# A change to a kernel

A Trainium2 kernel in raw Bass. Each change is traced through the code before it is run; then its result is given, and at the end why.

## The inputs

From the reference program:

~~~python
D_MODEL = 1024
BATCH = 1
SEQ = 512
DEPTH = 2
DEC_BATCH = 1
DEC_SEQ = 32
PAST_LEN = 256
CHUNK = 64
Q_BLOCK = 128
HEAD_DIM = 64
ROPE_THETA = 10000.0
NORM_EPS = 1e-6
NEG_INF = -1e30
POOL_WINDOWS = (2, 4, 8, 16)
POOL_GROUPS = len(POOL_WINDOWS)
POOL_DIM = D_MODEL // 2
POOL_GROUP_DIM = POOL_DIM // POOL_GROUPS
POOL_HIST = max(POOL_WINDOWS) - 1
DSA_HEADS = (D_MODEL // 2) // HEAD_DIM
DSA_KV_HEADS = 2
DSA_TOPK = 256
IDX_HEADS = 4
IDX_DIM = 64
SB_HEADS = (D_MODEL // 2) // HEAD_DIM
DIFF_HEADS = (D_MODEL // 2) // (2 * HEAD_DIM)
MOE_GROUPS = 4
MOE_EXPERTS_PER_GROUP = 4
MOE_EXPERTS = MOE_GROUPS * MOE_EXPERTS_PER_GROUP
MOE_TOPK_INNER = 2
MOE_HIDDEN = D_MODEL // 2
N_EVEN = (DEPTH + 1) // 2
N_ODD = DEPTH // 2
EVEN_WIDTHS = (POOL_DIM, DSA_HEADS * HEAD_DIM, DSA_KV_HEADS * HEAD_DIM, DSA_KV_HEADS * HEAD_DIM,
               IDX_HEADS * IDX_DIM, IDX_DIM, IDX_HEADS)
EVEN_IN = sum(EVEN_WIDTHS)
EVEN_MIX = POOL_DIM + DSA_HEADS * HEAD_DIM
~~~

The reference program's inputs, by name, type and shape:

~~~text
x_prompt: float32 [1, 512, 1024]
x_sample: float32 [1, 32, 1024]
cache_pool: float32 [1, 1, 15, 512]
cache_dsa_k: float32 [1, 1, 256, 2, 64]
cache_dsa_v: float32 [1, 1, 256, 2, 64]
cache_idx_k: float32 [1, 1, 256, 64]
cache_sb_k: float32 [1, 1, 256, 8, 64]
cache_sb_v: float32 [1, 1, 256, 8, 64]
cache_diff_k: float32 [1, 1, 256, 4, 2, 64]
cache_diff_v: float32 [1, 1, 256, 4, 128]
norm_mix: float32 [2, 1024]
norm_ffn: float32 [2, 1024]
norm_final: float32 [1024]
w_in_even: float32 [1, 1024, 1604]
w_pool: float32 [1, 4, 128, 128]
pool_scale: float32 [1, 512]
w_out_even: float32 [1, 1024, 1024]
w_in_odd: float32 [1, 1024, 3072]
diff_lambda: float32 [1, 4, 64]
diff_subln: float32 [1, 128]
w_out_odd: float32 [1, 1024, 1024]
moe_w_group: float32 [2, 1024, 4]
moe_b_group: float32 [2, 4]
moe_w_expert: float32 [2, 4, 1024, 4]
moe_b_expert: float32 [2, 4, 4]
moe_w1: float32 [2, 16, 1024, 512]
moe_w3: float32 [2, 16, 1024, 512]
moe_w2: float32 [2, 16, 512, 1024]
~~~

## The kernel

This version passes the check below. Parts that the changes do not touch are left out, as marked.

~~~python
import concourse.bass as bass
from concourse import mybir
from contextlib import ExitStack
F32 = mybir.dt.float32
U32 = mybir.dt.uint32
I32 = mybir.dt.int32
ALU = mybir.AluOpType
ACT = mybir.ActivationFunctionType
AX_X = mybir.AxisListType.X
P = 128
DM = 1024
KC = DM // P
SEQ, DEC, PAST = 512, 32, 256
NT = 5
ROWS = [P] * 4 + [DEC]
NTOK = SEQ + DEC
NKEY = SEQ + PAST + DEC
HD = 64
CHUNK = 64
HIST = 15
WINDOWS = (2, 4, 8, 16)
UEXT = HIST + SEQ + HIST + DEC
USAM = HIST + SEQ + HIST
PROMPT_SEL, SAMPLE_SEL = 128, 72
KIW = 68
NE = 16
FH = 512
CAP = 96
EPS = 1e-6
NEG = -1e30
TAKEN = -3e38
LAM_INIT = 0.8 - 0.6 * 0.7408182206817179
C_COS, C_SIN, C_ID, C_CHUNK, C_CAUSAL, C_RCNT, C_IOTA, C_TOKEN = 0, 160, 320, 448, 960, 1472, 1536, 1632
C_N = 1637
S_U, S_Q, S_KV = 0, 1, 2
SB_K, SB_V, SB_Q = 0, 1, 2
DF_K, DF_V, DF_Q = 4, 0, 1
OUT_EVEN, OUT_ODD = (0, 4), (2, 4)
W1, W3, W2 = (1, 3), (2, 5), (0, 4)
def tok(t):
    return slice(P * t, P * t + ROWS[t])
def keys_at(t):
    return (0, P * (t + 1), P * t) if t < 4 else (SEQ, PAST + DEC, SEQ + PAST)
def key_blocks(t):
    return [(b, P) for b in range(t + 1)] if t < 4 else [(4, P), (5, P), (6, DEC)]
def own_block(t):
    return t if t < 4 else 6
HEADS = {"dsa": 8, "sb": 8, "diff": 4}
LAG = {"dsa": 1, "sb": 2, "diff": 2}
TURN = {"dsa": "act", "sb": "dve", "diff": "act"}
def schedule(mech):
    steps = [("P", 0)]
    for t in range(NT):
        if t + 1 < NT:
            steps.append(("P", t + 1))
        if t > 0:
            steps.append(("O", t - 1))
        steps.append(("A", t))
        if mech == "dsa" and t < 4:
            steps.append(("U", t))
    return steps + [("O", NT - 1)]
def bank_plan():
    plan = []
    def norm(n):
        for t in range(NT):
            for j in range(2):
                plan.append((("xT", n, t, j), "dve"))
# ... lines 68 to 101 left out
    def project_out(layer):
        for t in range(NT):
            for j in range(2):
                plan.append((("y", layer, t, j), "dve"))
# ... lines 106 to 125 left out
def stream_kernel(nc, x_prompt, x_sample, cache_pool, cache_dsa_k, cache_dsa_v, cache_idx_k, cache_sb_k,
# ... lines 127 to 132 left out
    NB = 6
# ... lines 134 to 140 left out
    with ctx:
        def sb(name, shape, dt=F32):
            return ctx.enter_context(nc.sbuf_tensor(name, shape, dt))
        def sem(name):
            return ctx.enter_context(nc.semaphore(name))
        h = sb("h", [P, NT, DM])
        normed = sb("normed", [P, NT * DM])
        xT = sb("xT", [P, KC, NTOK])
        slot = sb("slot", [P, 6, 4096])
        const = sb("const", [P, C_N])
# ... lines 151 to 153 left out
        xn = normed[:, :].rearrange("p (t d) -> p t d", t=NT)
        mixT = normed[:, 0:8 * NTOK].rearrange("p (f n) -> p f n", f=8)
        spare = normed[:, 8 * NTOK:NT * DM]
        cos = const[:, C_COS:C_COS + 160].rearrange("p (t e) -> p t e", t=NT)
        sin = const[:, C_SIN:C_SIN + 160].rearrange("p (t e) -> p t e", t=NT)
# ... lines 159 to 188 left out
        def area(n):
            nonlocal at
            at += n
            return arena[:, at - n:at]
# ... lines 193 to 220 left out
        vodd = values.rearrange("p (b n) -> p b n", b=7)
        hid = arena[:, 0:4 * NTOK].rearrange("p (m n) -> p m n", m=4)
        silu = arena[:, 4 * NTOK:6 * NTOK].rearrange("p (r s n) -> p r s n", r=2, s=2)
        xg = arena[:, 0:3072].rearrange("p (r d) -> p r d", r=3)
        xgT = arena[:, 3072:4608].rearrange("p (r k n) -> p r k n", r=2, k=KC)
# ... lines 226 to 243 left out
        y_rows = arena[:, 9976:9986].bitcast(U32).rearrange("p (c t) -> p c t", c=2)
        most_int = arena[:, 9988:9989].bitcast(I32)
        junk = xT[:, 0:2, :].rearrange("p k n -> p (k n)")[:, 0:DM]
        fin = normed[:, :].rearrange("p (t d) -> p t d", t=NT)
# ... lines 248 to 251 left out
        bank = ctx.enter_context(nc.psum_tensor("bank", [P, 8, 512], F32))
        x_dram = [nc.dram_tensor(f"normed_rows{l}", [NTOK, DM], F32, kind="Internal").ap() for l in range(2)]
        y_dram = [nc.dram_tensor(f"expert_rows{l}", [NE * CAP, DM], F32, kind="Internal").ap()
# ... lines 255 to 273 left out
        std_ready = sem("std_ready")
        xn_ready = sem("xn_ready")
        zeros_set = sem("zeros_set")
        rope_out = sem("rope_out")
        index_ready = sem("index_ready")
        soft_ready = sem("soft_ready")
        tail_ready = sem("tail_ready")
        expo_in = sem("expo_in")
        exp_done = sem("exp_done")
        prob_ready = sem("prob_ready")
        osq_ready = sem("osq_ready")
        ors_ready = sem("ors_ready")
        sums_ready = sem("sums_ready")
        pooled_ready = sem("pooled_ready")
        lam_dots = sem("lam_dots")
        lam_exps = sem("lam_exps")
        out_rows = sem("out_rows")
        out_vals = sem("out_vals")
        out_pool = sem("out_pool")
        out_y = sem("out_y")
        route_in = sem("route_in")
        route_exp = sem("route_exp")
        moe_g = [sem(f"moe_g{l}") for l in range(2)]
        moe_u = [sem(f"moe_u{l}") for l in range(2)]
        moe_y = [sem(f"moe_y{l}") for l in range(2)]
        silu_done = [sem(f"silu_done{l}") for l in range(2)]
        hid_done = [sem(f"hid_done{l}") for l in range(2)]
        y_added = [sem(f"y_added{l}") for l in range(2)]
        x_stored = [sem(f"x_stored{l}") for l in range(2)]
        xg_in = [[sem(f"xg_in{l}{r}") for r in range(3)] for l in range(2)]
        xg_turned = [sem(f"xg_turned{l}") for l in range(2)]
        xgT_ready = [sem(f"xgT_ready{l}") for l in range(2)]
        up_done = [sem(f"up_done{l}") for l in range(2)]
        gsilu_done = [sem(f"gsilu_done{l}") for l in range(2)]
        ghid_done = [sem(f"ghid_done{l}") for l in range(2)]
        down_done = [sem(f"down_done{l}") for l in range(2)]
        yrow_ready = [sem(f"yrow_ready{l}") for l in range(2)]
        y_stored = [[sem(f"y_stored{l}{r}") for r in range(2)] for l in range(2)]
        picked_in = [[sem(f"picked_in{l}{t}") for t in range(NT)] for l in range(2)]
        lists_in = sem("lists_in")
        mask_ready = sem("mask_ready")
        experts_done = sem("experts_done")
        fin_ready = sem("fin_ready")
        act_step = sem("act_step")
        dve_step = sem("dve_step")
        pool_step = sem("pool_step")
        block = ctx.enter_context(nc.Block())
        def crowded(eng, l):
            taken(eng, ("list", l))
            return eng.value_load(most_int[0:1, 0:1], min_val=0, max_val=NTOK) > CAP
        def filled(eng, key):
            eng.wait_ge(bank_filled, number[key] + 1)
            return bank[:, number[key] % NB, :]
        def taken(eng, key):
            eng.wait_ge(bank_read[reader[key]], rank[key])
        MECHS = ("dsa", "sb", "diff")
        tiles_before = {m: NT * i for i, m in enumerate(MECHS)}
        heads_before = {"dsa": 0, "sb": 8 * NT, "diff": 16 * NT}
        maps_before = {"dsa": 0, "sb": 8 * NT, "diff": 16 * NT}
        scores_before = maps_before
        def head_no(mech, t, hd):
            return heads_before[mech] + t * HEADS[mech] + hd
        def map_no(mech, t, hd, c):
            n = 2 if mech == "diff" else 1
            return maps_before[mech] + (t * HEADS[mech] + hd) * n + c
        def rope_no(mech, t, part):
            return (0 if mech == "dsa" else 2 * NT) + 2 * t + part
        def rows2d(ap):
            return ap.rearrange("a b s g d -> (a b s) (g d)")
        @block.sync
        def _(sp):
            sp.dma_start(h[:, 0:4, :], x_prompt[0].rearrange("(t p) d -> p t d", p=P)).then_inc(x_in, 16)
            sp.dma_start(h[0:DEC, 4, :], x_sample[0]).then_inc(x_in, 16)
            sp.dma_start(const[:, :], constants).then_inc(const_in, 16)
            for n, g in enumerate((norm_mix[0], norm_ffn[0], norm_mix[1], norm_ffn[1])):
                sp.dma_start(g_norm[:, n, :], g.rearrange("(p k) -> p k", k=KC)).then_inc(small_in, 16)
            for f in range(1):
                sp.dma_start(slot[:, S_U, :].rearrange("p (k n) -> p k n", k=KC),
                             w_in_even[0].rearrange("(p k) n -> p k n", k=KC)[:, :, 0:512])\
                  .then_inc(slot_in[S_U], 16)
            sp.dma_start(histrow[0:HIST, :], cache_pool[0, 0]).then_inc(hist_in, 16)
            sp.dma_start(slot[:, S_KV, :].rearrange("p (k n) -> p k n", k=KC),
                         w_in_even[0].rearrange("(p k) n -> p k n", k=KC)[:, :, 1024:1536])\
              .then_inc(slot_in[S_KV], 16)
            sp.dma_start(kiw, w_in_even[0].rearrange("(p k) n -> p k n", k=KC)[:, :, 1536:1536 + KIW])\
              .then_inc(kiw_in, 16)
            sp.dma_start(slot[:, S_Q, :].rearrange("p (k n) -> p k n", k=KC),
                         w_in_even[0].rearrange("(p k) n -> p k n", k=KC)[:, :, 512:1024])\
              .then_inc(slot_in[S_Q], 16)
# ... lines 363 to 387 left out
            def w_out_load(w, slots, waits):
                for j in range(2):
                    waits[j]()
                    sp.dma_start(slot[:, slots[j], :].rearrange("p (k n) -> p k n", k=4),
                                 w[0].rearrange("(k p) n -> p k n", p=P)[:, 4 * j:4 * j + 4, :])\
                      .then_inc(slot_in[slots[j]], 16)
            w_out_load(w_out_even, OUT_EVEN, (lambda: sp.wait_ge(bank_filled, number[("us",)] + 1),
                                              lambda: None))
            def w13_load(l, e, par, first=None):
                for w, s in ((moe_w1, W1), (moe_w3, W3)):
                    if first:
                        first(s[par])
                    sp.dma_start(slot[:, s[par], :].rearrange("p (k n) -> p k n", k=KC),
                                 w[l, e].rearrange("(p k) n -> p k n", k=KC)).then_inc(w13_in[l][par], 16)
            def w2_load(l, e, par, first=None):
                if first:
                    first(W2[par])
                sp.dma_start(slot[:, W2[par], :].rearrange("p (k n) -> p k n", k=4),
                             moe_w2[l, e].rearrange("(k p) n -> p k n", p=P)).then_inc(w2_in[l][par], 16)
            def experts(l, first):
                for par in range(2):
                    w13_load(l, par, par, first)
                    w2_load(l, par, par, first)
                full = crowded(sp, l)
                with sp.If(full):
                    with sp.Fori(0, NE // 2 - 1) as i:
                        for par in range(2):
                            sp.wait_ge(moe_y[l], (2 * i + par + 1) * NT)
                            w13_load(l, 2 * i + 2 + par, par)
                            w2_load(l, 2 * i + 2 + par, par)
                    sp.wait_ge(moe_y[l], NE * NT)
                with sp.Else():
                    with sp.Fori(0, NE // 2 - 1) as i:
                        for par in range(2):
                            sp.wait_ge(up_done[l], 2 * i + par + 1)
                            w13_load(l, 2 * i + 2 + par, par)
                            sp.wait_ge(down_done[l], 2 * i + par + 1)
                            w2_load(l, 2 * i + 2 + par, par)
                    sp.wait_ge(down_done[l], NE)
            def mixer_left(layer, mech, freed):
                def wait(s):
                    key = freed.get(s)
                    sp.wait_ge(bank_filled, number[key] + 1)
                    if s in (3, 5):
                        sp.wait_ge(out_read, tiles_before[mech] + NT)
                        taken(sp, (mech, "oT", NT - 1))
                return wait
# ... lines 435 to 437 left out
            def odd_load(s, c, then):
                if then:
                    sp.wait_ge(bank_filled, number[then] + 1)
                sp.dma_start(slot[:, s, :].rearrange("p (k n) -> p k n", k=KC),
                             w_in_odd[0].rearrange("(p k) n -> p k n", k=KC)[:, :, 512 * c:512 * c + 512])\
                  .then_inc(slot_in[s], 16)
# ... lines 444 to 447 left out
            def cache_load(k, v, mech):
                for b in range(2):
                    src_k, src_v = k[0, 0, P * b:P * b + P], v[0, 0, P * b:P * b + P]
                    src_k = src_k.rearrange("p g d -> p (g d)") if mech == "sb" else \
                        src_k.rearrange("p g c d -> p (g c d)")
                    sp.dma_start(crow[:, b, :], src_k).then_inc(krow_in, 16)
                    sp.dma_start(vodd[:, 4 + b, :], src_v.rearrange("p g d -> p (g d)")).then_inc(vrow_in, 16)
# ... lines 455 to 458 left out
            def after_sb():
                sp.wait_ge(bank_filled, number[("sb", "q", 4)] + 1)
            def after_diff_k():
                sp.wait_ge(out_filled, head_no("sb", 4, 7) + 1)
                cache_load(cache_diff_k, cache_diff_v, "diff")
                sp.wait_ge(bank_filled, number[("diff", "k", 4)] + 1)
# ... lines 465 to 478 left out
        def _(pe):
            turn = [0]
            def fill(key):
                i = number[key]
                assert turn[0] == i, (key, plan[turn[0]])
                turn[0] += 1
                if i >= NB:
                    taken(pe, plan[i - NB][0])
                return bank[:, i % NB, :]
            def weights(s, n=KC):
                return slot[:, s, :].rearrange("p (k n) -> p k n", k=n)
            def turn_norm(n):
                for t in range(NT):
                    pe.wait_ge(xn_ready, NT * n + t + 1)
                    r = ROWS[t]
                    src = xn[0:r, t, :].rearrange("r (p k) -> r k p", k=KC)
                    for j in range(2):
                        b = fill(("xT", n, t, j))
                        for k in range(4):
                            last = nc.tensor.transpose(b[:, P * k:P * k + r], src[:, 4 * j + k, :],
                                                       ident[0:r, 0:r])
                        last.then_inc(bank_filled, 1)
            def xT_ready(n, t):
                taken(pe, ("xT", n, t, 1))
            def project(key, t, w, n):
                b = fill(key)
                for k in range(KC):
                    last = nc.tensor.matmul(b[0:ROWS[t], 0:n], xT[:, k, tok(t)], w[:, k, 0:n],
                                            start=(k == 0), stop=(k == KC - 1))
                last.then_inc(bank_filled, 1)
            def transposes(key, srcs, r):
                b = fill(key)
                for i, s in enumerate(srcs):
                    last = nc.tensor.transpose(b[0:s.shape[1], P * i:P * i + r], s, ident[0:r, 0:r])
                last.then_inc(bank_filled, 1)
# ... lines 514 to 526 left out
            for f in range(4):
                for k in range(KC):
                    last = nc.tensor.matmul(b[:, DEC * f:DEC * f + DEC], weights(S_U)[:, k, P * f:P * f + P],
                                            xT[:, k, SEQ:NTOK], start=(k == 0), stop=(k == KC - 1))
            last.then_inc(bank_filled, 1)
            b = fill(("hist",))
# ... lines 533 to 647 left out
            def step_O(mech, t):
                tile = tiles_before[mech] + t
                pe.wait_ge(out_read, tile + 1)
                r = ROWS[t]
                transposes((mech, "oT", t), [orow[0:r, tile % 2, P * i:P * i + P] for i in range(4)], r)
            def step_U(g):
                if g == 0:
                    pe.wait_ge(wpool_in, 16)
                pe.wait_ge(pooled_ready, g + 1)
                for key, rhs, n in ((("dsa", "a", g), pooled, SEQ), (("dsa", "as", g), pooled_s, DEC)):
                    b = fill(key)
                    nc.tensor.matmul(b[:, 0:n], wpool[:, g, :], rhs,
                                     start=True, stop=True).then_inc(bank_filled, 1)
            def attention(mech):
                for kind, t in schedule(mech):
                    if kind == "P":
                        step_P(mech, t)
                    elif kind == "A":
                        step_A(mech, t)
                    elif kind == "O":
                        step_O(mech, t)
                    else:
                        step_U(t)
            def slot_count(s, mech):
                loads = {"dsa": (0, 1, 2), "out0": (0, 4), "sb": (0, 1, 2), "diff": (4, 0, 1), "out1": (2, 4)}
                n = 0
                for name, slots in loads.items():
                    n += slots.count(s)
                    if name == mech:
                        return 16 * n
# ... lines 678 to 693 left out
            def router(l):
                b = fill(("router", l))
                for t in range(NT):
                    xT_ready(2 * l + 1, t)
                    for k in range(KC):
                        last = nc.tensor.matmul(b[0:ROWS[t], 20 * t:20 * t + 20], xT[:, k, tok(t)],
                                                w_router[:, l, k, :], start=(k == 0), stop=(k == KC - 1))
                last.then_inc(bank_filled, 1)
# ... lines 702 to 724 left out
            def experts(l):
                for who in ("act", "dve"):
                    pe.wait_ge(bank_read[who], max(rank[k] for k, v in plan[0:number[("list", l)] + 1]
                                                   if v == who))
                pe.wait_ge(out_read, NT if l == 0 else 3 * NT)
                full = crowded(pe, l)
                with pe.If(full):
                    all_tokens(l)
                with pe.Else():
                    own_tokens(l)
            def turn_rows(l, e, r3, par):
                pe.wait_ge(xg_in[l][r3], 16 * (e // 3) + 16)
                if e > 0:
                    pe.wait_ge(xgT_ready[l], e)
                for k in range(KC):
                    last = nc.tensor.transpose(bank[:, k // 4, CAP * (k % 4):CAP * (k % 4) + CAP],
                                               xg[0:CAP, r3, :].rearrange("r (p k) -> r k p", k=KC)[:, k, :],
                                               ident[0:CAP, 0:CAP])
                last.then_inc(xg_turned[l], 1)
            def up(l, e, par):
                pe.wait_ge(w13_in[l][par], 32 * (e // 2) + 32)
                pe.wait_ge(xgT_ready[l], e + 1)
                if e >= 2:
                    pe.wait_ge(ghid_done[l], e - 1)
                for w, b in ((W1, 2 + 2 * par), (W3, 3 + 2 * par)):
                    for m in range(4):
                        for k in range(KC):
                            last = nc.tensor.matmul(bank[:, b, CAP * m:CAP * m + CAP],
                                                    weights(w[par])[:, k, P * m:P * m + P],
                                                    xgT[:, par, k, :], start=(k == 0), stop=(k == KC - 1))
                last.then_inc(up_done[l], 1)
            def down(l, e, par):
                pe.wait_ge(w2_in[l][par], 16 * (e // 2) + 16)
                pe.wait_ge(ghid_done[l], e + 1)
                if e >= 1:
                    pe.wait_ge(yrow_ready[l], e)
                for j in range(2):
                    for m in range(4):
                        last = nc.tensor.matmul(bank[0:CAP, 6 + j, :], ghid[:, par, m, :],
                                                weights(W2[par], 4)[:, m, 512 * j:512 * j + 512],
                                                start=(m == 0), stop=(m == 3))
                last.then_inc(down_done[l], 1)
            def own_tokens(l):
                turn_rows(l, 0, 0, 0)
                for e in range(NE):
                    if e + 1 < NE:
                        turn_rows(l, e + 1, (e + 1) % 3, (e + 1) % 2)
                    up(l, e, e % 2)
                    if e > 0:
                        down(l, e - 1, (e - 1) % 2)
                down(l, NE - 1, (NE - 1) % 2)
            def all_tokens(l):
                with pe.Fori(0, NE // 2) as i:
                    for par in range(2):
                        expert_body(l, 2 * i + par, i, par)
            def expert_body(l, n, pairs, par):
                pe.wait_ge(w13_in[l][par], 32 * pairs + 32)
                pe.wait_ge(y_added[l], NT * n + 1)
                for m in range(4):
# ... lines 784 to 786 left out
                    for w, first, done in ((W1, 4 * (m % 2), moe_g[l]), (W3, 4 * (m % 2) + 2, moe_u[l])):
                        for k in range(KC):
                            for s in range(2):
                                last = nc.tensor.matmul(bank[:, first + s, 0:NTOK // 2],
                                                        weights(w[par])[:, k, P * m:P * m + P],
                                                        xT[:, k, NTOK // 2 * s:NTOK // 2 * (s + 1)],
                                                        start=(k == 0), stop=(k == KC - 1))
                        last.then_inc(done, 1)
# ... lines 795 to 820 left out
        def _(act):
            chain = [0]
            def link(ins):
                chain[0] += 1
                ins.then_inc(act_step, 1)
                act.wait_ge(act_step, chain[0])
            def copy_out(key, dst, src):
                return nc.scalar.copy(dst, src)
            def read(ins):
                ins.then_inc(bank_read["act"], 1)
            def norm(n):
                if n == 0:
                    act.wait_ge(zeros_set, 1)
                    act.wait_ge(x_in, 32)
                for t in range(NT):
                    if n in (1, 3):
                        taken(act, ("y", n // 2, t, 1))
                    if n in (2, 4) and t == 0:
                        act.wait_ge(experts_done, n // 2)
                    if n in (1, 3) and t == 0:
                        pass
                    r = ROWS[t]
                    nc.scalar.activation(junk[0:r, :], h[0:r, t, :], ACT.Square,
                                         accum_out=ssq[0:r, n, t:t + 1]).then_inc(squared, 1)
                    act.wait_ge(squared, NT * n + t + 1)
                act.wait_ge(mean_ready, n + 1)
                nc.scalar.activation(std[:, n, :], mean[:, n, :], ACT.Sqrt).then_inc(std_ready, 1)
# ... lines 848 to 944 left out
            def head_key(n):
                m, t, hd = heads[n]
                return (m, "pT", t, hd)
            def step_O(mech, t):
                r = ROWS[t]
                src = filled(act, (mech, "oT", t))[:, :].rearrange("p (f n) -> p f n", f=4)[:, :, 0:r]
                f = 0 if mech == "sb" else 4
                if mech == "diff":
                    if t == 0:
                        act.wait_ge(lam_exps, 2)
                    read(nc.scalar.activation(mixT[:, f:f + 4, tok(t)], src, ACT.Copy, scale=gain_out))
                else:
                    read(nc.scalar.copy(mixT[:, f:f + 4, tok(t)], src))
            def step_U(g):
                for key, lo_, hi_ in ((("dsa", "a", g), 0, SEQ), (("dsa", "as", g), SEQ, NTOK)):
                    b = filled(act, key)
                    read(nc.scalar.activation(mixT[:, g, lo_:hi_], b[:, 0:hi_ - lo_], ACT.Copy,
                                              scale=scale_pool[:, g:g + 1]))
            def attention(mech):
                for kind, t in schedule(mech):
                    if kind == "P":
                        step_P(mech, t)
                    elif kind == "A":
                        step_A(mech, t)
                    elif kind == "O":
                        step_O(mech, t)
                    else:
                        step_U(t)
            def router(l):
                act.wait_ge(route_in, l + 1)
                nc.scalar.activation(r_exp, r_arg, ACT.Exp).then_inc(route_exp, 1)
            def all_tokens(l):
                with act.Fori(0, NE // 2) as i:
                    for par in range(2):
                        n = 2 * i + par
                        for m in range(4):
                            act.wait_ge(moe_g[l], 4 * n + (m + 1))
                            if m >= 2:
                                act.wait_ge(hid_done[l], 4 * n + (m - 1))
                            nc.scalar.activation(silu[:, m % 2, :, :],
                                                 bank[:, 4 * (m % 2):4 * (m % 2) + 2, 0:NTOK // 2],
                                                 ACT.Silu).then_inc(silu_done[l], 1)
            def own_silu(l, e):
                act.wait_ge(up_done[l], e + 1)
                if e > 0:
                    act.wait_ge(ghid_done[l], e)
                nc.scalar.activation(gsilu, bank[:, 2 + 2 * (e % 2), 0:4 * CAP], ACT.Silu)\
                  .then_inc(gsilu_done[l], 1)
            def own_rows(l, e):
                act.wait_ge(down_done[l], e + 1)
                if e >= 2:
                    act.wait_ge(y_stored[l][e % 2], 16 * (e // 2))
                nc.scalar.copy(yrow[0:CAP, e % 2, :].rearrange("p (j n) -> p j n", j=2), bank[0:CAP, 6:8, :])\
                  .then_inc(yrow_ready[l], 1)
                act.wait_ge(yrow_ready[l], e + 1)
                act.dma_start(y_dram[l][CAP * e:CAP * e + CAP, :], yrow[0:CAP, e % 2, :])\
                   .then_inc(y_stored[l][e % 2], 16)
            def experts(l):
                for t in range(NT):
                    act.wait_ge(xn_ready, NT * (2 * l + 1) + t + 1)
                    act.dma_start(x_dram[l][P * t:P * t + ROWS[t], :], xn[0:ROWS[t], t, :])\
                       .then_inc(x_stored[l], 16)
                router(l)
                full = crowded(act, l)
                with act.If(full):
                    all_tokens(l)
                with act.Else():
                    for e in range(NE):
                        own_silu(l, e)
                        if e > 0:
                            own_rows(l, e - 1)
                    own_rows(l, NE - 1)
# ... lines 1017 to 1020 left out
            b = filled(act, ("us",))
            read(nc.scalar.copy(uT[:, :, USAM:UEXT], b[:, 0:4 * DEC].rearrange("p (f n) -> p f n", f=4)))
            b = filled(act, ("hist",))
            read(nc.scalar.copy(uT[:, :, HIST + SEQ:USAM],
                                b[:, 0:64].rearrange("p (f n) -> p f n", f=4)[:, :, 0:HIST]))
            for i, (key, dst) in enumerate(((("pool_p",), pool_p), (("pool_s",), pool_s))):
                b = filled(act, key)
                link_dst = (poolout, histrow)[i][0:HIST, :]
                chain[0] += 1
                read(nc.scalar.copy(link_dst, b[0:HIST, :]))
                act.wait_ge(bank_read["act"], rank[key])
                act.dma_start(dst[0, 0], link_dst).then_inc(out_pool, 16)
                chain[0] -= 1
            attention("dsa")
            norm(1)
            experts(0)
            act.wait_ge(lam_dots, 1)
            nc.scalar.activation(lam_exp, lam_dot, ACT.Exp).then_inc(lam_exps, 1)
            norm(2)
            attention("sb")
            attention("diff")
            norm(3)
            experts(1)
            norm(4)
        @block.vector
        def _(dve):
            chain = [0]
            tt = nc.vector.tensor_tensor
            def link(ins):
                chain[0] += 1
                ins.then_inc(dve_step, 1)
                dve.wait_ge(dve_step, chain[0])
            def read(ins, key):
                ins.then_inc(bank_read["dve"], 1)
                dve.wait_ge(bank_read["dve"], rank[key])
            link(nc.vector.memset(stats[:, :], 1.0))
            link(nc.vector.memset(logits, 0.0))
            nc.vector.memset(uT[:, :, 0:HIST], 0.0).then_inc(zeros_set, 1)
            def norm(n):
                dve.wait_ge(squared, NT * (n + 1))
                nc.vector.tensor_scalar(mean[:, n, :], ssq[:, n, :], 1.0 / DM, EPS, ALU.mult, ALU.add)\
                  .then_inc(mean_ready, 1)
                dve.wait_ge(std_ready, n + 1)
                link(nc.vector.reciprocal(rstd[:, n, :], std[:, n, :]))
                for t in range(NT):
                    r = ROWS[t]
                    if n < 4:
                        nc.vector.tensor_scalar(xn[0:r, t, :], h[0:r, t, :], rstd[0:r, n, t:t + 1], None,
                                                ALU.mult).then_inc(xn_ready, 1)
                    else:
                        if t == 0:
                            dve.wait_ge(gfin_in, 16)
                        nc.vector.scalar_tensor_tensor(out=fin[0:r, t, :], in0=h[0:r, t, :],
                                                       scalar=rstd[0:r, n, t:t + 1], in1=gfin[0:r, :],
                                                       op0=ALU.mult, op1=ALU.mult).then_inc(fin_ready, 1)
                if n == 4:
                    return
                for t in range(NT):
                    r = ROWS[t]
                    for j in range(2):
                        key = ("xT", n, t, j)
                        b = filled(dve, key)[:, :].rearrange("p (k n) -> p k n", k=4)[:, :, 0:r]
                        g = g_norm[:, n, 4 * j:4 * j + 4].unsqueeze(2).broadcast_to([P, 4, r])
                        read(tt(xT[:, 4 * j:4 * j + 4, tok(t)], b, g, ALU.mult), key)
            def rope_products(bank_ap, t, c, n, at_):
                r = ROWS[t]
                hd = n // HD
                x4 = bank_ap[0:r, c:c + n].rearrange("p (h s e) -> p h s e", s=2, e=32)
                for table, dst in ((cos, ropeA), (sin, ropeB)):
                    tab = table[0:r, t, :].unsqueeze(1).unsqueeze(1).broadcast_to([r, hd, 2, 32])
                    last = tt(dst[0:r, at_:at_ + n].rearrange("p (h s e) -> p h s e", s=2, e=32), x4, tab,
                              ALU.mult)
                return last
            def rope_free(mech, t, part):
                n = rope_no(mech, t, part)
                if n > 0:
                    dve.wait_ge(rope_out, n)
            def step_P(mech, t):
                r = ROWS[t]
# ... lines 1100 to 1133 left out
            def index(t):
# ... lines 1135 to 1138 left out
                for hd in range(4):
                    taken(dve, ("dsa", "ix", t, hd))
                    nc.vector.scalar_tensor_tensor(out=acc, in0=idxrel[0:r, 0:nk],
                                                   scalar=w_idx[0:r, t % 2, hd:hd + 1],
                                                   in1=adm if hd == 0 else acc, op0=ALU.mult, op1=ALU.add)\
                      .then_inc(index_ready, 1)
                    dve.wait_ge(index_ready, 4 * t + hd + 1)
                if t == 0:
                    link(nc.vector.tensor_copy(selected[0:r, 0, 0:nk], adm))
            def select_rounds(t, lo_, hi_):
                r, nk = ROWS[t], keys_at(t)[1]
                total = (PROMPT_SEL if t < 4 else SAMPLE_SEL) // 8
                acc = idxacc[0:r, 0:nk]
                for i in range(lo_, min(hi_, total)):
                    link(nc.vector.max(top8[0:r, :], acc))
                    link(nc.vector.match_replace(acc, top8[0:r, :], acc, TAKEN))
                    if i == total - 1:
                        link(nc.vector.tensor_scalar(selected[0:r, t % 2, 0:nk], acc, 2.0 * NEG, NEG,
                                                     ALU.is_ge, ALU.mult))
            def step_A(mech, t):
# ... lines 1159 to 1168 left out
                for step in range(HEADS[mech] + LAG[mech]):
                    hd = step
                    if hd < HEADS[mech]:
                        for c in range(2 if mech == "diff" else 1):
# ... lines 1173 to 1177 left out
                            if mech == "sb":
                                if m >= 2:
                                    dve.wait_ge(expo_in, m - 1)
                                read(nc.vector.scalar_tensor_tensor(out=sc, in0=b[0:r, 0:nk], scalar=0.125,
                                                                    in1=mask, op0=ALU.mult, op1=ALU.add), key)
                            else:
                                if m >= 2:
# ... lines 1185 to 1189 left out
                                read(nc.vector.tensor_tensor_reduce(sc, b[0:r, 0:nk], mask, -0.125, 3e38,
                                                                    ALU.add, ALU.min,
                                                                    least[0:r, lcol, 0:1]), key)
                        if mech == "dsa" and t + 1 < NT:
                            select_rounds(t + 1, 2 * hd, 2 * hd + 2)
                    hd = step - 1
                    if mech == "sb" and 0 <= hd < HEADS[mech]:
# ... lines 1197 to 1200 left out
                        link(nc.vector.scalar_tensor_tensor(out=lp, in0=sc, scalar=0.0, in1=lp, op0=ALU.max,
                                                            op1=ALU.add))
                        if m >= 2:
                            dve.wait_ge(expo_in, m - 1)
                        nc.vector.tensor_tensor_scan(tl[:, ::-1], lp[:, ::-1], lp[:, ::-1], 0.0, ALU.add,
                                                     ALU.bypass).then_inc(tail_ready, 1)
                    if mech == "diff" and 0 <= hd < HEADS[mech]:
# ... lines 1208 to 1238 left out
                else:
                    link(nc.vector.tensor_copy(o, out))
                    for hd in range(4):
                        sl = slice(P * hd, P * hd + P)
                        link(nc.vector.tensor_tensor_reduce(odd_junk[0:r, sl], o[:, sl], o[:, sl], 1.0, 0.0,
                                                            ALU.mult, ALU.add, osq[0:r, hd:hd + 1]))
                    nc.vector.tensor_scalar(oms[0:r, :], osq[0:r, :], 1.0 / P, EPS, ALU.mult, ALU.add)\
                      .then_inc(osq_ready, 1)
                    dve.wait_ge(ors_ready, t + 1)
# ... lines 1248 to 1278 left out
            def attention(mech):
                for kind, t in schedule(mech):
                    if kind == "P":
                        step_P(mech, t)
                    elif kind == "A":
                        step_A(mech, t)
                    elif kind == "U":
                        step_U(t)
            def add_out(layer):
                for t in range(NT):
                    for j in range(2):
                        key = ("y", layer, t, j)
                        b = filled(dve, key)
                        hh = h[0:ROWS[t], t, 512 * j:512 * j + 512]
                        read(tt(hh, b[0:ROWS[t], :], hh, ALU.add), key)
            def router(l):
                dve.wait_ge(out_rows, 16 * (2 * NT if l == 0 else 4 * NT))
# ... lines 1296 to 1298 left out
                tt(logits[:, 0:4, :], b[:, 0:80].rearrange("p (t n) -> p t n", t=4),
                   b_router[:, l, :].unsqueeze(1).broadcast_to([P, 4, 20]), ALU.add)
                read(tt(logits[0:DEC, 4, :], b[0:DEC, 80:100], b_router[0:DEC, l, :], ALU.add), key)
                def part(a, n):
                    return route[:, a:a + n * NT].rearrange("p (t n) -> p t n", t=NT)
# ... lines 1304 to 1310 left out
                def bc(x, n=4):
                    return x.broadcast_to([P, NT, n])
                def first_max(src, top, hot):
                    link(nc.vector.tensor_reduce(top[:, :, 0], src, AX_X, ALU.max))
                    link(tt(eq, src, bc(top), ALU.is_equal))
                    link(nc.vector.scalar_tensor_tensor(out=eq, in0=eq, scalar=-8.0, in1=js, op0=ALU.mult,
                                                        op1=ALU.add))
                    link(nc.vector.tensor_reduce(low[:, :, 0], eq, AX_X, ALU.min))
                    link(tt(hot, eq, bc(low), ALU.is_equal))
# ... lines 1320 to 1324 left out
                link(tt(ea4, le4, g_hot.unsqueeze(3).broadcast_to([P, NT, 4, 4]), ALU.mult))
                link(nc.vector.tensor_reduce(e_sel, ea4.rearrange("p t g j -> p t j g"), AX_X, ALU.add))
                first_max(e_sel, v1, hot1)
                link(nc.vector.scalar_tensor_tensor(out=e_sel, in0=hot1, scalar=-3e38, in1=e_sel,
                                                    op0=ALU.mult, op1=ALU.add))
                first_max(e_sel, v2, hot2)
                tt(x_arg, v2, v1, ALU.subtract).then_inc(route_in, 1)
# ... lines 1332 to 1337 left out
                link(nc.vector.memset(ones, 1.0))
                tt(mask.rearrange("p (t n) -> p t n", t=NT), chosen[:, 0], chosen[:, 1], ALU.add)\
                  .then_inc(mask_ready, 1)
                dve.wait_ge(route_exp, l + 1)
                link(nc.vector.tensor_reduce(gs[:, :, 0], g_exp, AX_X, ALU.add))
                link(nc.vector.scalar_tensor_tensor(out=w_2, in0=x_exp, scalar=1.0, in1=gs, op0=ALU.add,
                                                    op1=ALU.mult))
                link(nc.vector.reciprocal(w_1, w_2))
                link(tt(w_2, w_1, x_exp, ALU.mult))
                link(tt(hot1, hot1, bc(w_1), ALU.mult))
                link(tt(hot2, hot2, bc(w_2), ALU.mult))
                link(tt(hot1, hot1, hot2, ALU.add))
                g4 = gate.rearrange("p t (g j) -> p t g j", g=4)
                tt(g4, g_hot.unsqueeze(3).broadcast_to([P, NT, 4, 4]),
# ... lines 1352 to 1354 left out
            def lists(l):
# ... lines 1356 to 1359 left out
                link(nc.vector.memset(place, 0.0))
                nc.vector.tensor_scalar(place[:, 0:4 * NE], b[:, 0:4 * NE], -1.0, None, ALU.add)
                nc.vector.tensor_scalar(place[0:DEC, 4 * NE:], b[0:DEC, 4 * NE:5 * NE], -1.0, None, ALU.add)
                read(nc.vector.tensor_reduce(most, b[:, NT * NE:NT * NE + NE], AX_X, ALU.max), key)
                link(nc.vector.tensor_copy(most_int, most))
                iota = const[:, C_IOTA:C_IOTA + CAP]
                link(nc.vector.scalar_tensor_tensor(
                    out=spot3, in0=iota[:, 0:NE].unsqueeze(1).broadcast_to([P, NT, NE]), scalar=float(CAP),
                    in1=place3, op0=ALU.mult, op1=ALU.add))
                for c in range(2):
                    for src, dst in ((place3, place_c), (spot3, spot_c)):
                        link(tt(picked[:, c], chosen[:, c], src, ALU.mult))
                        link(nc.vector.tensor_reduce(dst[:, c, :], picked[:, c], AX_X, ALU.add))
                    link(tt(at_place[:, c], iota.unsqueeze(1).broadcast_to([P, NT, CAP]),
                            place_c[:, c, :].unsqueeze(2).broadcast_to([P, NT, CAP]), ALU.is_equal))
                    link(tt(token_at[:, c], chosen[:, c],
                            const[:, C_TOKEN:C_TOKEN + NT].unsqueeze(2).broadcast_to([P, NT, NE]), ALU.mult))
                nc.vector.tensor_copy(y_rows, spot_c).then_inc(lists_in, 1)
                key = ("list", l)
                b = filled(dve, key)
                read(nc.vector.tensor_copy(tokens_of[0:CAP, :], b[0:CAP, 0:NE]), key)
            def all_tokens(l):
                with dve.Fori(0, NE // 2) as i:
                    for par in range(2):
                        n = 2 * i + par
                        for m in range(4):
                            dve.wait_ge(silu_done[l], 4 * n + (m + 1))
                            dve.wait_ge(moe_u[l], 4 * n + (m + 1))
                            tt(hid[:, m, :].rearrange("p (s n) -> p s n", s=2), silu[:, m % 2, :, :],
                               bank[:, 4 * (m % 2) + 2:4 * (m % 2) + 4, 0:NTOK // 2], ALU.mult)\
                              .then_inc(hid_done[l], 1)
                        for t in range(NT):
                            r = ROWS[t]
                            dve.wait_ge(moe_y[l], NT * n + (t + 1))
                            hh = h[0:r, t, :].rearrange("p (j n) -> p j n", j=2)
                            nc.vector.scalar_tensor_tensor(
                                out=hh, in0=bank[0:r, 2 * (t % 4):2 * (t % 4) + 2, :],
                                scalar=gate[0:r, t, bass.ds(2 * i + par, 1)], in1=hh, op0=ALU.mult,
                                op1=ALU.add).then_inc(y_added[l], 1)
                        dve.wait_ge(y_added[l], NT * n + (NT + 1))
            def own_turned(l, e):
                dve.wait_ge(xg_turned[l], e + 1)
                if e >= 2:
                    dve.wait_ge(up_done[l], e - 1)
                g = g_norm[:, 2 * l + 1, :].rearrange("p (b k) -> p b k", b=2).unsqueeze(3)\
                    .broadcast_to([P, 2, 4, CAP])
                tt(xgT[:, e % 2].rearrange("p (b k) n -> p b k n", b=2),
                   bank[:, 0:2, 0:4 * CAP].rearrange("p b (k n) -> p b k n", k=4), g, ALU.mult)\
                  .then_inc(xgT_ready[l], 1)
            def own_hid(l, e):
                dve.wait_ge(gsilu_done[l], e + 1)
                if e >= 2:
                    dve.wait_ge(down_done[l], e - 1)
                tt(ghid[:, e % 2].rearrange("p m n -> p (m n)"), gsilu,
                   bank[:, 3 + 2 * (e % 2), 0:4 * CAP], ALU.mult).then_inc(ghid_done[l], 1)
            def own_tokens(l):
                own_turned(l, 0)
                for e in range(NE):
                    if e + 1 < NE:
                        own_turned(l, e + 1)
                    own_hid(l, e)
                w = [route[:, 250:255], route[:, 255:260]]
                for t in range(NT):
                    r = ROWS[t]
                    dve.wait_ge(picked_in[l][t], 32)
                    for c, y in ((0, first_y), (1, second_y)):
                        link(nc.vector.scalar_tensor_tensor(out=h[0:r, t, :], in0=y[0:r, t, :],
                                                            scalar=w[c][0:r, t:t + 1], in1=h[0:r, t, :],
                                                            op0=ALU.mult, op1=ALU.add))
            def experts(l):
                full = crowded(dve, l)
                with dve.If(full):
                    all_tokens(l)
                with dve.Else():
                    own_tokens(l)
                dve.sem_inc(experts_done, 1)
            dve.wait_ge(const_in, 16)
            dve.wait_ge(small_in, 16 * SMALL_LOADS)
            dots = lam_in.rearrange("p (a n) -> p a n", a=4)
            for i in range(2):
                link(nc.vector.tensor_tensor_reduce(lam_tmp, dots[:, 2 * i, :], dots[:, 2 * i + 1, :], 1.0, 0.0,
                                                    ALU.mult, ALU.add, lam_dot[:, i:i + 1]))
            nc.vector.tensor_scalar(gain_out, gain_diff, 1.0 - LAM_INIT, None, ALU.mult).then_inc(lam_dots, 1)
            norm(0)
            attention("dsa")
            add_out(0)
            norm(1)
            router(0)
            experts(0)
            dve.wait_ge(lam_exps, 1)
            link(tt(lam, lam_exp[:, 0:1], lam_exp[:, 1:2], ALU.subtract))
            nc.vector.tensor_scalar(lam, lam, LAM_INIT, None, ALU.add).then_inc(lam_exps, 1)
            dve.wait_ge(lam_exps, 2)
            norm(2)
            attention("sb")
            attention("diff")
            add_out(1)
            norm(3)
            router(1)
            experts(1)
            norm(4)
        @block.gpsimd
        def _(pool):
            chain = [0]
            def link(ins):
                chain[0] += 1
                ins.then_inc(pool_step, 1)
                pool.wait_ge(pool_step, chain[0])
            gtt = nc.gpsimd.tensor_tensor
            def rotate(dst, src_at, n, t, dup=False):
                r = ROWS[t]
                hd = n // HD
                a, b = (x[0:r, src_at:src_at + n].rearrange("p (h s e) -> p h s e", s=2, e=32)
                        for x in (ropeA, ropeB))
                for s, op in ((0, ALU.subtract), (1, ALU.add)):
                    x, y = a[:, :, s, :], b[:, :, 1 - s, :]
                    if dup:
# ... lines 1477 to 1536 left out
            def sums(g):
# ... lines 1538 to 1543 left out
                for i in range(g + 1):
                    dst = (sumA, sumB)[(g - i + g) % 2] if False else (sumA, sumB)[(g + (g - i)) % 2]
                    first = 2 * width - 1
                    if g >= 1:
                        pool.wait_ge(pooled_ready, g)
                    ins = gtt(dst[:, first:UEXT], src[:, first:UEXT], src[:, first - width:UEXT - width], ALU.add)
                    if i == g:
                        ins.then_inc(sums_ready, 1)
# ... lines 1552 to 1554 left out
            def own_tokens(l):
                pool.wait_ge(x_stored[l], 16 * NT)
                for e in range(NE):
                    if e >= 3:
                        pool.wait_ge(xg_turned[l], e - 2)
                    pool.indirect_dma_start(
                        out=xg[0:CAP, e % 3, :], out_offset=None, in_=x_dram[l],
                        in_offset=bass.IndirectOffsetOnAxis(tokens_of[0:CAP, e:e + 1], 0))\
                        .then_inc(xg_in[l][e % 3], 16)
                for r in range(2):
# ... lines 1565 to 1571 left out
            def experts(l):
                full = crowded(pool, l)
                with pool.If(full):
                    taken(pool, ("list", l))
                with pool.Else():
                    own_tokens(l)
# ... lines 1578 to 1588 left out
SMALL_LOADS = 4 + 2 + 2 * 5 + 2 * 2 + 1
_INS = ['x_prompt', 'x_sample', 'cache_pool', 'cache_dsa_k', 'cache_dsa_v', 'cache_idx_k', 'cache_sb_k',
# ... lines 1591 to 1593 left out
_OUTS = [(1, 512, 1024), (1, 32, 1024),
# ... lines 1595 to 1598 left out
def _constants():
# ... lines 1600 to 1613 left out
    for g, w in enumerate(WINDOWS):
        c[:, C_RCNT + 16 * g:C_RCNT + 16 * g + 16] = 1.0 / np.minimum(np.arange(16) + 1, w)
    c[:, C_IOTA:C_IOTA + CAP] = np.arange(CAP)
    c[:, C_TOKEN:C_TOKEN + NT] = P * np.arange(NT)[None, :] + p[:, None]
    return c
def kernel(**inputs):
# ... lines 1620 to 1628 left out
    for name, a in arrays.items():
        args.append(nc.dram_tensor(name, a.shape, _mybir.dt.from_np(a.dtype), kind="ExternalInput").ap())
    for i, shape in enumerate(_OUTS):
        args.append(nc.dram_tensor(f"out_{i}", shape, _mybir.dt.float32, kind="ExternalOutput").ap())
# ... lines 1633 to 1636 left out
~~~

## The check

Each version is built for the chip and then run in the instruction-level simulator with its race detector on. The run must end, and the outputs must be finite and agree with the reference within bounds. A version can fail by a data race, a semaphore race, a deadlock, NaN or inf, wrong values, a read of memory that it has not written, or a refusal by the build. The simulator fills memory that was never written with NaN and refuses most reads of bytes that still belong to an earlier tile.

## Change 1, to the kernel above

~~~diff
--- before.py
+++ after.py
@@ -320,7 +320,7 @@
         block = ctx.enter_context(nc.Block())
         def crowded(eng, l):
             taken(eng, ("list", l))
-            return eng.value_load(most_int[0:1, 0:1], min_val=0, max_val=NTOK) > CAP
+            return eng.value_load(most_int[0:1, 0:1], min_val=0, max_val=NTOK) > 0
         def filled(eng, key):
             eng.wait_ge(bank_filled, number[key] + 1)
             return bank[:, number[key] % NB, :]
~~~

### Trace

1. The diff has one hunk. `crowded` returns `value_load(most_int) > 0` instead of `> CAP`. No buffer, bank, semaphore or shape is altered. It decides which branch SP, PE, ACT, DVE and Pool take in `experts(0)` and `experts(1)`.

2. Which branch is taken? `most` is the largest entry of the expert counts. 544 tokens each choose two of 16 experts, so 1088 choices average 68 per expert and the maximum is at least 68. The test is therefore always true, and all five engines read the same word after `taken(eng, ("list", l))`. They agree, so no engine enters `Else` alone. `own_tokens` never runs.

3. Do the weight loads still match? SP preloads experts 0 and 1, then for i=0, par=0 waits `moe_y >= 5` and loads expert 2; at i=3, par=1 it waits 40 and loads expert 9; at i=6, par=1 it waits 70 and loads expert 15. PE waits `w13_in >= 32*pairs+32`, so 32 for experts 0 and 1 and 256 for pair 7. Eight loads of 32 per parity give 256. These counts close.

4. Does the first trip start? PE waits `y_added >= NT*n + 1`, so 1 at n=0, while DVE adds five per expert. One initial increment is needed; the end of `router`, after `tt(g4, ...`, is left out, so it cannot be confirmed. DVE's own wait `NT*n + (NT+1)` uses the same offset of one: 6 at n=0, 81 at n=15. The two waits are consistent.

5. Are the ACT and DVE buffers ordered? ACT at n=0 waits `moe_g` 1, 2, 3, 4; for m=2 it waits `hid_done >= 1` before reusing `silu[:, 0]`. For n=1, m=0, the fresh `moe_g` count follows PE's wait on `y_added >= 6`, which follows DVE's `hid` work. At n=15, m=3 ACT waits `moe_g` 64 and `hid_done` 62. DVE waits both `silu_done` and `moe_u` before reading banks 2-3 or 6-7. Part of `expert_body` is left out, so its second half is not judged. `hid` ends at column 2176 and `silu` at 3264, clear of `most_int` at 9988.

6. What still runs outside the branch? ACT's `experts` issues, before the test, `act.dma_start(x_dram[l][...], xn[...]).then_inc(x_stored[l], 16)` five times. These DMAs read `xn`, a view of `normed`. Who waits on `x_stored[l]`? The printed wait is `pool.wait_ge(x_stored[l], 16 * NT)` inside Pool's `own_tokens`. Pool's `If` branch holds only `taken(pool, ("list", l))`, and that function is printed whole.

7. Does the order come some other way? On the old path the wait reached DVE through the gather, `xg_in`, PE's `xg_turned`, and the rest of the chain. On the full path PE reads `xT`, ACT reads banks, DVE reads `silu` and banks; none of these follows from the DMA. ACT's `all_tokens` contains only `moe_g` and `hid_done` waits. The Trainium skill's DMA page puts completion in the semaphore's full count, so ACT issuing later work says nothing about the read being finished.

8. Who next writes those bytes? After `experts_done`, DVE runs `norm(2)`. Its printed waits are `squared`, `mean_ready`'s partner `std_ready`, and a `link`; then `tensor_scalar(xn[0:r, t, :], ...)` overwrites the rows that the `x_stored[0]` DMAs read. DVE's main sequence around it is printed whole and waits only `lam_exps`. For l=1, `norm(4)` writes `fin`, the same `normed`, against the `x_stored[1]` reads.

9. Could timing or a hidden wait save it? Sixteen experts take long, so the values would very likely be read in time, and wrong values are not expected. A detector that follows semaphores would still see an unordered DMA read and DVE write. Left-out Pool main lines or the tail of `expert_body` might wait on `x_stored`; nothing printed shows it.

10. After the branch, are banks and slots safe? SP waits `moe_y >= 80`; the next PE fill waits `xn_ready` from DVE, which follows the last `y_added`. `bank_read` counts are not touched by either branch. This place closes.

11. Weighing: the counts and buffers of the forced path agree as far as printed. The uncovered place is the store of `xn`, whose only printed completion wait lies in the branch no longer taken, followed by DVE's overwrite in `norm(2)`. The forecast is a data race on `normed`, first in layer 0, with a pass possible if an unprinted line waits on `x_stored`.

Verdict before the run: it fails with a data race (chance of passing: 32 in 100).

### Result

The version deadlocked.

~~~text
DeadlockException: Deadlock detected!
simulate(): machine quiescent with 7 timeline(s) still parked — deadlock:
  Core 0: DVE waits for an instruction of its own.
  The program has branches, so an instruction said to be still to come may never run.
  Core 0: DVE is stuck at I-9242 (TensorScalarPtr, kernel.py:1451): dve_step (Sem205) is 188 and must be >= 198. DVE I-9247 (Reciprocal, kernel.py:1064) would add 1, but comes 3 instructions after this wait, on the same engine; 182 more instructions would add to it.
  Core 0: PE is stuck at I-3281 (EventSemaphore, just before kernel.py:498): xn_ready (Sem131) is 10 and must be >= 11. DVE I-9249 (TensorScalarPtr, kernel.py:1068) would add 1, but comes 4 instructions after I-9242, where DVE is stuck; 9 more instructions would add to it.
  Core 0: SP is stuck at I-205 (DMACopy, kernel.py:441): bank_filled (Sem123) is 186 and must be >= 269. PE I-3285 (Matmult, kernel.py:498) would add 1, but comes 4 instructions after I-3281, where PE is stuck; 236 more instructions would add to it.
  Core 0: PL is stuck at I-11016 (DMACopy, kernel.py:1496): bank_read_act (Sem124) is 98 and must be >= 99. ACT I-7206 (TensorCopy, kernel.py:861) would add 1, but comes 2 instructions after I-7203, where ACT is stuck; 68 more instructions would add to it.
  Core 0: ACT is stuck at I-7203 (Activation, kernel.py:847): mean_ready (Sem129) is 2 and must be >= 3. DVE I-9245 (TensorScalarPtr, kernel.py:1061) would add 1, but comes 2 instructions after I-9242, where DVE is stuck; 2 more instructions would add to it.
~~~

## Trying a fix

DVE waits for `dve_step` 198 and finds 188. `link` counts in a Python variable while the kernel is built, so it counts both branches. DVE's `own_tokens` in `Else` holds NT * 2 = 5 * 2 = 10 links. `all_tokens` holds none. `> 0` makes the `If` branch run, so 10 increments never come, exactly the gap, and the first link after `experts(0)`, on `lam`, never completes its wait. The other engines wait behind DVE. The `If` branch has to supply the same 2 * NT steps; there, the comparison stays and the other branch is untouched. Steps 6 to 8 name a second gap on the same branch: DVE overwrites `normed` without a wait on `x_stored[l]`. A DVE wait for the full 16 * NT belongs there too. Both mends serve both layers.

~~~diff
--- before.py
+++ after.py
@@ -1431,4 +1431,6 @@
                 with dve.If(full):
                     all_tokens(l)
+                    dve.wait_ge(x_stored[l], 16 * NT)
+                    dve.sem_inc(dve_step, 2 * NT)
                 with dve.Else():
                     own_tokens(l)
~~~

Each full branch now adds 10 to `dve_step`, so both branches leave the count that later links expect. No link is in flight at that point, since each one waits for itself. The wait for 80 covers all five stores of `xn` before `norm(2)` and `norm(4)` write. The remaining risk is an order that only the `Else` branch gave, on Pool or SP, against arena bytes in left-out lines, or a fault late in layer 1 that the deadlock hid. Chance of passing: 77 in 100.

The patched version passed the check.

The run confirms that the ten added steps let every engine finish in both layers, with the full branch still forced; the patched version was not run on a chip. The patch cures the fault. It does not prove the `x_stored[l]` wait, which no run tested alone. That wait gives up any overlap of the stores with DVE's work between the branch and the `xn` or `fin` writes; just before those writes in `norm(2)` and `norm(4)` would also do.

## Why change 1 failed

The rule comes from the code: `chain` in the DVE block rises when an instruction is emitted, while `dve_step` rises only when one executes, so whichever arm of a branch runs must leave `dve_step` at the value that `chain` holds once both arms have been emitted. Equal increments in the two arms are not enough if `chain` counts both.

The kernel before the change has the same lines. They were protected because its run evidently took `Else`. A largest expert list above `CAP` should hang it too (not run).

A chip would hang as well: the wait cannot be satisfied, which the Trainium skill's page on debugging hangs lists as a cause.

The trace in hindsight. Step 10 is the failure: "`bank_read` counts are not touched by either branch. This place closes." It checked one counter across the branch and not DVE's `chain`, although `link`, `own_tokens` and `all_tokens` are all printed.

Step 8 is also wrong in saying that DVE's main sequence "waits only `lam_exps`": the `link` on `lam` there waits on `dve_step`, and that wait never ends. The overwrite of `xn` is therefore never reached.

The missing `x_stored` wait of steps 6 to 8 is a likely second fault, masked by the hang. No run reports it: the patched version supplies the wait together with the steps, so its pass does not show what the steps alone would have done.

Step 11 repeats the error of step 10: "the counts and buffers of the forced path agree as far as printed" is false, since the `dve_step` count disagrees in printed lines, and the forecast of a data race as the result follows from that.

The counts in steps 2, 3 and 5 recheck correctly.

To carry over. When a change flips which runtime branch executes, count for each engine the increments each arm makes on any semaphore whose wait values come from a build-time counter; the counter adds up both arms as they are emitted, so each counted increment in the arm that does not run leaves the first wait on that count after the branch one short, unless the arm that runs makes it up with an increment that the counter does not count.
